# A change to a kernel

A Trainium2 kernel in raw Bass. Each change is traced through the code before it is run; then its result is given, and at the end why.

## The inputs

From the reference program:

~~~python
D_MODEL = 1024
BATCH = 1
SEQ = 128
DEPTH = 1
DEC_BATCH = 1
DEC_SEQ = 256
PAST_LEN = 128
GRID_W = 64
GLA_HEADS = 4
GLA_DK = 128
GLA_DV = 256
GLA_QK = GLA_HEADS * GLA_DK
GLA_VW = GLA_HEADS * GLA_DV
GLA_RANK = 16
GLA_TAU = 16.0
CHUNK = 64
DIFF_HEADS = 8
DIFF_DH = 64
DIFF_QK = DIFF_HEADS * 2 * DIFF_DH
DIFF_VW = DIFF_HEADS * 2 * DIFF_DH
Q_BLOCK = 128
ROPE_BASE = 10000.0
ROPE_AXIS_DIM = DIFF_DH // 2
N_EXPERTS = 16
EXPERT_FF = 2816
CAPACITY_FACTOR = 2
EPS = 1e-6
IN_SIZES = (GLA_QK, GLA_QK, GLA_VW, GLA_VW, GLA_RANK, GLA_RANK, DIFF_QK, DIFF_QK, DIFF_VW, D_MODEL, D_MODEL)
IN_WIDTH = 2 * GLA_QK + 2 * GLA_VW + 2 * GLA_RANK + 2 * DIFF_QK + DIFF_VW + 2 * D_MODEL
kernel_name = 'hybrid_gla_diffattn_ec_dit_step'
~~~

The reference program's inputs, by name, type and shape:

~~~text
x_prompt: float32 [1, 128, 1024]
x_sample: float32 [1, 256, 1024]
cache_diff_k: float32 [1, 1, 128, 8, 2, 64]
cache_diff_v: float32 [1, 1, 128, 8, 128]
state_gla_fwd: float32 [1, 1, 4, 128, 256]
state_gla_bwd: float32 [1, 1, 4, 128, 256]
c: float32 [1, 1024]
c_ctx: float32 [1024]
w_mod: float32 [1, 1024, 6144]
b_mod: float32 [1, 6144]
w_in: float32 [1, 1024, 8224]
w_alpha_f: float32 [1, 16, 512]
b_alpha_f: float32 [1, 512]
w_alpha_b: float32 [1, 16, 512]
b_alpha_b: float32 [1, 512]
gla_norm_g: float32 [1, 256]
w_proj_a: float32 [1, 1024, 1024]
lambda_q1: float32 [1, 64]
lambda_k1: float32 [1, 64]
lambda_q2: float32 [1, 64]
lambda_k2: float32 [1, 64]
subln_g: float32 [1, 128]
w_proj_b: float32 [1, 1024, 1024]
w_out: float32 [1, 1024, 1024]
ln1_g: float32 [1, 1024]
ln1_b: float32 [1, 1024]
w_router: float32 [1, 1024, 16]
w_exp_gate: float32 [1, 16, 1024, 2816]
w_exp_up: float32 [1, 16, 1024, 2816]
w_exp_down: float32 [1, 16, 2816, 1024]
ln2_g: float32 [1, 1024]
ln2_b: float32 [1, 1024]
~~~

## The kernel

This version passes the check below. Parts that the changes do not touch are left out, as marked.

~~~python
from collections import namedtuple
from contextlib import ExitStack
import numpy as np
import concourse.bass as bass
from concourse import mybir
ALU = mybir.AluOpType
ACT = mybir.ActivationFunctionType
AX = mybir.AxisListType
F32 = mybir.dt.float32
I32 = mybir.dt.int32
U32 = mybir.dt.uint32
F32R = mybir.dt.float32r
P = 128
D = 1024
KT = D // P
SEQ, DEC, PAST = 128, 256, 128
T = (SEQ + DEC) // P
NT = T * P
BANK = 512
GRID_W = 64
GH, DK, DV, RANK, CHUNK = 4, 128, 256, 16, 64
NCH = NT // CHUNK
GLA_TAU = 16.0
AH, DH = 8, 64
NKEY = NT + PAST
LAM_INIT = 0.8 - 0.6
ROPE_HALF = DH // 4
NE, FF = 16, 2816
CAP_C, CAP_L = 2 * SEQ // NE, 2 * DEC // NE
SLOT = 64
LAT0, CTX0, END0 = 0, CAP_L, CAP_L + CAP_C
# ... lines 32 to 37 left out
ORDER = (1, 2, 0)
# ... lines 39 to 45 left out
PAIR = [n % 2 for n in range(WO_FIRST)] + [2, 0]
# ... lines 47 to 58 left out
HALF_MAJOR = [(n, h) for h in range(2) for n in range(T)]
# ... lines 60 to 79 left out
J_PB = _out_jobs("pb", "pb", HALF_MAJOR)
# ... lines 81 to 89 left out
GLA_UPD = {0: [(0, 0), (0, 1), (1, 1), (1, 0)], 1: [(0, 2), (0, 3), (0, 4), (1, 5), (1, 4), (1, 3)]}
ATT_ITEMS = [(t, h) for t in range(T) for h in range(AH)]
F_HT, F_QT, F_KT, F_OA, F_OD = ((KT * f, KT) for f in range(5))
F_M, F_H2 = ((5 * KT + 2 * T * f, 2 * T) for f in range(2))
# ... lines 94 to 115 left out
QUARTER = 2 * FF
RING = 6 * QUARTER
FT = FF // (2 * P)
# ... lines 119 to 121 left out
FCH = [(0, 4), (4, 8), (8, 11)]
UNIT = T * D
WS0 = RING - WSLOTS * KT * BANK
def trunk_layer(nc, x_prompt, x_sample, cache_k, cache_v, st_f, st_b, c, c_ctx, w_mod, b_mod, w_in,
# ... lines 126 to 128 left out
    mods = nc.dram_tensor("mods", (2, 6, D), F32, kind="Internal").ap()
    with ExitStack() as ctx:
# ... lines 131 to 133 left out
        def sem(name):
            return ctx.enter_context(nc.semaphore(name))
# ... lines 136 to 149 left out
        X, H, O1, O2, O3, O4 = (sb(n, [P, UNIT]) for n in ("X", "H", "O1", "O2", "O3", "O4"))
# ... lines 151 to 154 left out
        banks = ctx.enter_context(nc.psum_tensor("banks", [P, 8, BANK], F32))
        ident = kf[:, 0:P]
# ... lines 157 to 159 left out
        def s(name, a=0, b=None):
            lo, hi = SM[name]
            return sm[:, lo + a:(lo + b if b is not None else hi)]
        def rows(t):
            return t.rearrange("p (t d) -> p t d", t=T)
        def reg(a, n):
            return ring[:, a:a + n]
# ... lines 167 to 185 left out
        x_r, xn = rows(X[:]), rows(O2[:])
# ... lines 187 to 210 left out
        SV = [B[:, i * 1536:(i + 1) * 1536].rearrange("p (u v) -> p u v", v=DV) for i in range(2)]
        eb = s("eb").rearrange("p (w c) -> p w c", w=2)
        o_a = rows(O1[:])
        qd, kd, vd = rows(O3[:]), rows(O4[:]), rows(O2[:])
        qT = cols(reg(0, UNIT))
        kT = reg(UNIT, AH * NKEY).rearrange("p (h n) -> p h n", n=NKEY)
        vc = reg(7168, D)
        kc = reg(8192, D)
        rope_tmps = [A[:, 1024 + i * 256:1280 + i * 256] for i in range(4)]
        pp = [[Dm[:, (i * 4 + q) * 384:(i * 4 + q + 1) * 384] for q in range(4)] for i in range(2)]
        o_d = rows(O3[:])
        ra, ga, gb = rows(E), rows(O4[:]), rows(reg(0, UNIT))
        merged = rows(reg(UNIT, UNIT))
# ... lines 224 to 234 stand in the diff
        r0 = 2 * D + KT * NE
        aff = O3[:, r0:r0 + T * NE].rearrange("p (t e) -> p t e", t=T)
        rst = O3[:, r0 + 48:r0 + 64]
        slots = O1[0:NE, D + 384:D + 512]
        gates = O1[0:NE, D + 512:D + 640]
        idxu = O1[0:NE, D + 640:D + 704].bitcast(U32)
        idxT, gateT = H[:, 704:720], H[:, 720:736]
        slot_bc = H[:, 1024:1024 + NE * SLOT].rearrange("p (e s) -> p e s", e=NE)
        g2s, l2g, l2b = (O1[:, i * D:(i + 1) * D] for i in range(3))
        hid = O2[:, 0:HALF]
# ... lines 245 to 256 stand in the diff
            r = GLA_UPD[q][u][1] % 2
            n = sum(1 for w, ch in GLA_UPD[q][:u] if ch % 2 == r)
            b = 4 + r if n < 2 else 6 - 4 * r
            return banks[:, b, (n % 2) * DV:(n % 2 + 1) * DV]
# ... lines 261 to 297 left out
        job_done = sem("job_done")
        job_out = {"a": sem("job_copied_by_scalar"), "v": sem("job_copied_by_vector")}
        tb_done = sem("turned")
# ... lines 301 to 329 left out
        att_ocp = sem("att_outputs_copied")
        od_sq = sem("att_deviations")
        gates_on = sem("gates_on")
        oa_g = sem("gla_gated")
# ... lines 334 to 347 stand in the diff
        rt_aff = sem("router_probs")
        rt_tr = sem("router_probs_turned")
        rt_slots = sem("slots_ready")
        rt_lat = sem("latent_slots_ready")
# ... lines 352 to 355 left out
        rt_tt = sem("slots_turned")
        rt_cols = sem("slot_columns_ready")
        land_g = [sem(f"gate_quarter{i}_loaded") for i in range(4)]
        land_u = [sem(f"up_quarter{i}_loaded") for i in range(4)]
        land_d = [sem(f"down_group{i}_loaded") for i in range(4)]
        gate_used = sem("gate_quarters_used")
        up_used = sem("up_quarters_used")
# ... lines 363 to 370 stand in the diff
        hidt_cp = sem("hidden_turned_copied")
        y_cp = sem("expert_out_copied")
        comb_done = sem("combined")
        acc_done = sem("accumulated")
# ... lines 375 to 401 left out
        def wait_high_slot(eng, n):
            if n < 2:
                eng.wait_ge(mod0_used, 4 * n + 4)
            elif n == WO_FIRST:
                eng.wait_ge(job_done, J_PA[-1] + 1)
            else:
                eng.wait_ge(job_done, last_job_of(before_in_pair(n)[-1]) + 1)
        gate_v = [w_gate[0], w_up[0]]
        @block.sync
        def _(sp):
# ... lines 412 to 414 left out
            sp.dma_start(x_r[:, 0, :], x_prompt[0]).then_inc(ld_x[0], 16)
            sp.dma_start(x_r[:, 1:3, :], x_sample[0].rearrange("(t p) d -> p t d", p=P)).then_inc(ld_x[1], 16)
            for k in range(KT):
                sp.dma_start(wslot[k // 2].rearrange("p k n -> p (k n)")[:, k % 2 * 2 * D:(k % 2 + 1) * 2 * D],
                             w_mod[0, k * P:(k + 1) * P, 0:2 * D]).then_inc(ld_mod0[k], 16)
            sp.dma_start(wab, w_in[0].rearrange("(k p) n -> p k n", p=P)[:, :, C_AB:C_AB + 2 * RANK]).then_inc(ld_ab, 16)
            def load_chunk(n):
                if n < 2:
                    sp.wait_ge(mod0_used, 4 * n + 2)
                elif n == WO_FIRST:
                    sp.wait_ge(job_done, J_PA[-1] + 1)
                else:
                    sp.wait_ge(low_used, before_in_pair(n)[-1] + 1)
                dst = wslot[2 * PAIR[n]] if PAIR[n] < 2 else reg(4 * UNIT, KT * BANK).rearrange("p (k n) -> p k n", k=KT)
                sp.dma_start(dst, w_chunk(n)).then_inc(wsem[PAIR[n]], 16)
            def load_pieces(i0, i1):
                for i in range(i0, i1):
# ... lines 432 to 434 left out
                    sp.dma_start(piece[i % 2], w_mod[0, k * P:(k + 1) * P, 2 * D * (b + 1):2 * D * (b + 2)]).then_inc(ld_piece[i % 2], 16)
# ... lines 436 to 469 left out
            for q in range(2, 4):
                sp.wait_ge(gate_used, q - 1)
                load_quarter(1, q)
            for g in range(4):
                if g == 0:
                    sp.wait_ge(gate_used, 4)
                else:
                    sp.wait_ge(up_used, min(g, 2))
                down(0, g)
            with sp.Fori(1, NE) as e:
                for q, (used, n) in enumerate(((up_used, 1), (up_used, 0), (down_used, 3), (down_used, 2))):
                    sp.wait_ge(used, e * 4 - n)
                    sp.dma_start(quarter(q), gate_up(0, e, q)).then_inc(land_g[q], 16)
                for q, (used, n) in enumerate(((down_used, -1), (down_used, 0), (gate_used, 1), (gate_used, 2))):
                    sp.wait_ge(used, e * 4 + n)
                    sp.dma_start(quarter((4 + q) % 6), gate_up(1, e, q)).then_inc(land_u[q], 16)
                for g, (used, n) in enumerate(((gate_used, 4), (up_used, 1), (up_used, 2), (up_used, 2))):
                    sp.wait_ge(used, e * 4 + n)
                    down(e, g)
            for t in range(T):
                sp.wait_ge(f_ready, t + 1)
                dst = y_prompt[0] if t == 0 else y_sample[0, (t - 1) * P:t * P, :]
                sp.dma_start(dst, x_r[:, t, :]).then_inc(stored, 16)
# ... lines 493 to 496 left out
        def _(pool):
# ... lines 498 to 507 left out
            pool.dma_start(resetm, k_r[0:1].to_broadcast((P, NT))).then_inc(ld_small, 16)
# ... lines 509 to 511 left out
            for i, v in enumerate((lq1, lk1, lq2, lk2)):
                pool.dma_start(lamv[:, i * DH:(i + 1) * DH], v.to_broadcast((P, DH))).then_inc(ld_small, 16)
# ... lines 514 to 524 left out
            for h in range(GH):
                i = 2 * h
                pool.wait_ge(gla_s, 10 * h + 4)
                for w, dst in enumerate((new_f, new_b)):
                    pool.dma_start(dst[0, 0, h], SV[i % 2][:, 2 * w + 1, :]).then_inc(gla_st, 16)
# ... lines 530 to 538 left out
            pool.wait_ge(od_rs, 1)
            for t in range(T):
                v = o_d[:, t, :].rearrange("p (h v) -> p h v", h=AH)
                pool.tensor_tensor(v, v, s("eb", AH * t, AH * t + AH)[:, :, None].to_broadcast((P, AH, P)), ALU.mult).then_inc(od_g, 1)
# ... lines 543 to 567 stand in the diff
            pool.wait_ge(rt_all, 1)
            pool.dma_start(l2g, ln2_g.to_broadcast((P, D))).then_inc(ld_end, 16)
            pool.dma_start(l2b, ln2_b.to_broadcast((P, D))).then_inc(ld_end, 16)
        @block.tensor
        def _(pe):
            turned = [0]
            def batch(srcs):
                b = turned[0]
                if b >= 2:
                    pe.wait_ge(tb_out[b % 2], (b - 2) // 2 + 1)
                for i, src in enumerate(srcs):
                    x = pe.transpose(banks[:, 2 + b % 2, i * P:(i + 1) * P], src, ident)
                x.then_inc(tb_done, 1)
                turned[0] += 1
            def job(j, k0=0, k1=KT):
# ... lines 583 to 597 left out
                else:
                    a_hi, a_lo = {"pa": (oaT_high, oaT_low), "pb": (odT_high, odT_low),
                                  "wo": (mT_high, mT_low)}.get(kind, (hT_high, hT_low))
                    last = j == last_job_of(chunk)
# ... lines 602 to 623 left out
                if k1 == KT:
                    x.then_inc(job_done, 1)
# ... lines 626 to 642 left out
            pe.transpose(banks[:, 4, 0:16], crow_s, ident[0:16, 0:16]).then_inc(c_turned, 1)
# ... lines 644 to 698 left out
            def gla_out(i):
# ... lines 700 to 706 left out
                for a, t in enumerate(GLA_TILES[q]):
# ... lines 708 to 710 left out
                    pe.matmul(out, AS[i % 2][:, a, :], va[:, t, h * DV:(h + 1) * DV], start=True, stop=False,
                              skip_group_check=True)
# ... lines 713 to 800 left out
            def turn_half(src, n, b):
                t = ORDER[n]
                batch([src[:, t, k * P:(k + 1) * P] for k in range(4 * b, 4 * b + 4)])
            def turn_tile(src, n):
                for b in range(2):
                    turn_half(src, n, b)
            for n, j in enumerate(J_PB):
                job(j)
# ... lines 809 to 820 stand in the diff
                t = ORDER[n]
                pe.wait_ge(rt_aff, n + 1)
                pe.transpose(lat_probs[:, (t - 1) * P:t * P] if t else context_probs, aff[:, t, :], ident).then_inc(rt_tr, 1)
            wait_tile(pe, F_M, 0)
            job(J_WO[0])
            wait_job_copied(pe, J_PB[-1])
            turn_tile(merged, 2)
            job(J_WO[1])
            wait_tile(pe, F_M, 1)
            job(J_WO[2])
            job(J_WO[3])
# ... lines 832 to 873 stand in the diff
                                  start=True, stop=True)
                x.then_inc(rt_all, 1)
            def rows_so_far(ns):
                for n in ns:
# ... lines 878 to 914 stand in the diff
                wd = reg(DOWN0, FF // P * D).rearrange("p (i w d) -> p i w d", w=2, d=D)
# ... lines 916 to 921 stand in the diff
                            for w in range(2):
# ... lines 923 to 934 stand in the diff
            expert(NE - 1, last=True)
        def wait_turned(eng, b):
            eng.wait_ge(tb_done, b + 1)
        def family_copies(eng, f, copy, parity, beside=None):
            for k in range(parity, KT, 2):
                wait_turned(eng, f[0] + k)
                copy(k, banks[:, 2 + k % 2, :]).then_inc(tb_out[parity], 1)
                if beside:
                    beside(k)
        def tile_copy(eng, f, n, dst, copy, parity):
            t = ORDER[n]
            wait_turned(eng, f[0] + 2 * n + parity)
            copy(dst[:, 4 * parity:4 * parity + 4, t * P:(t + 1) * P],
                 banks[:, 2 + parity, :].rearrange("p (k n) -> p k n", n=P)).then_inc(tb_out[parity], 1)
        @block.scalar
        def _(act):
            steps = [0]
            def link(x):
                steps[0] += 1
                x.then_inc(a_chain, 1)
                act.wait_ge(a_chain, steps[0])
            def cp(out, in_, scale=1.0):
                return act.activation(out, in_, ACT.Copy, scale=scale)
            def job_copy(j):
                kind, chunk, i, half, who = JOBS[j]
                assert who == "a"
                act.wait_ge(job_done, j + 1)
# ... lines 962 to 964 left out
                else:
                    dst = {"va": va, "qd": qd, "kd": kd, "vd": vd, "ra": ra, "ga": ga, "gb": gb}[kind]
# ... lines 967 to 973 left out
            def split_high(n, k0=0, k1=KT):
# ... lines 975 to 977 left out
                for k in range(k0, k1):
                    cp(w_high_of(n, k), w_raw(n, k)).then_inc(w_high, 1)
# ... lines 980 to 1008 left out
            cp(modrow[0], banks[:, 6, :]).then_inc(mod_copied, 1)
# ... lines 1010 to 1074 left out
            for i in range(n + 2):
                if i < n:
                    exps(i)
                if 1 <= i <= n:
                    nk = 1 if ATT_ITEMS[i - 1][0] == 0 else 3
                    act.wait_ge(att_t, i)
                    cp(pp[(i - 1) % 2][3][:, 0:nk * P], banks[:, 6, 0:nk * P]).then_inc(att_tcp, 1)
# ... lines 1082 to 1090 left out
            act.activation(s("eb", 24, 48), s("eb", 0, 24), ACT.Sqrt, scale=1.0 / (2 * DH), bias=s("eps")).then_inc(od_sq, 1)
# ... lines 1092 to 1104 left out
            act.activation(O4[:], O4[:], ACT.Sigmoid).then_inc(gates_on, 1)
# ... lines 1106 to 1109 left out
            def merged_high(n):
                t = ORDER[n]
                for parity in range(2):
                    wait_turned(act, F_M[0] + 2 * n + parity)
                    cp(mT_high[:, 4 * parity:4 * parity + 4, t * P:(t + 1) * P],
                       banks[:, 2 + parity, :].rearrange("p (k n) -> p k n", n=P)).then_inc(mt_high, 1)
            for n in range(T):
                merged_high(n)
            def router_exps(n):
                t = ORDER[n]
                act.wait_ge(rt_max, n + 1)
                act.activation(aff[:, t, :], banks[:, 4 + t, 0:NE], ACT.Exp, bias=rst[:, 3 + t:4 + t],
                               accum_out=rst[:, 6 + t:7 + t]).then_inc(rt_exp, 1)
            def times_alpha(n):
                t = ORDER[n]
                act.activation(x_r[:, t, :], x_r[:, t, :], ACT.Copy, scale=ALPHA).then_inc(acc_done, 2)
            def x1_dev(n, m):
# ... lines 1127 to 1157 stand in the diff
            def expert(e):
                act.wait_ge(gate_used, e * 4 + 4)
                for b, (i0, i1) in enumerate(FCH):
                    act.activation(hid[:, i0 * P:i1 * P], banks[:, b, 0:(i1 - i0) * P], ACT.Silu).then_inc(silu_done, 1)
                for b, (i0, i1) in enumerate(FCH):
                    act.wait_ge(hidt_done, e * 3 + b + 1)
# ... lines 1164 to 1173 stand in the diff
        @block.vector
        def _(dve):
            steps = [0]
            def note(x):
                steps[0] += 1
                return x.then_inc(v_chain, 1)
            def settle():
                dve.wait_ge(v_chain, steps[0])
            def link(x):
                note(x)
                settle()
            def half_stats(t, w, src=x_r):
                bn = s("bn").rearrange("p (t w n) -> p t w n", t=T, n=6)
                note(dve.bn_stats(bn[:, t, w, :], src[:, t, w * BANK:(w + 1) * BANK]))
            def stats(t, src=x_r, ws=(0, 1)):
# ... lines 1189 to 1193 left out
            def rstd(t):
                link(dve.reciprocal(s("rstd", t, t + 1), s("std", t, t + 1)))
            def affine(dst, t, g, b, src=x_r, cs=slice(0, D)):
                link(dve.scalar_tensor_tensor(out=dst[:, t, cs], in0=src[:, t, cs], scalar=s("mv", 2 * t, 2 * t + 1), in1=g[:, cs],
                                              op0=ALU.subtract, op1=ALU.mult))
                return dve.scalar_tensor_tensor(out=dst[:, t, cs], in0=dst[:, t, cs], scalar=s("rstd", t, t + 1), in1=b[:, cs],
                                                op0=ALU.mult, op1=ALU.add)
            def job_copy(j):
                kind, chunk, i, half, who = JOBS[j]
                assert who == "v"
                dve.wait_ge(job_done, j + 1)
                b = banks[:, j % 2, :]
                cs = slice(half * BANK, (half + 1) * BANK)
# ... lines 1207 to 1224 left out
                else:
                    if kind == "ga":
                        dve.wait_ge(kv_stored, 32)
                    dst = {"vd": vd, "ra": ra, "ga": ga}[kind]
# ... lines 1229 to 1242 left out
            for t in range(T):
                dve.tensor_scalar(xn[:, t, :], x_r[:, t, :], s("mv", 2 * t, 2 * t + 1), s("rstd", t, t + 1),
                                  ALU.subtract, ALU.mult).then_inc(xn_ready, 1)
# ... lines 1246 to 1309 left out
            full = (P, GH * NCH, CHUNK)
# ... lines 1311 to 1334 left out
            def rope(key, half):
                src, jobs = {"q": (qd, J_QD), "k": (kd, J_KD)}[key]
                for t in (1, 2):
# ... lines 1338 to 1340 left out
                    cs = ropec[:, t - 1][:, None].to_broadcast((P, AH, 2, ROPE_HALF))
# ... lines 1342 to 1351 left out
            for i, (h, q) in enumerate(GLA_ITEMS):
# ... lines 1353 to 1369 left out
                for u, (w, ch) in enumerate(GLA_UPD[q]):
                    up = gla_up(q, u)
                    dst = SV[i % 2][:, u, :]
                    first = u % len([x for x in GLA_UPD[q] if x[0] == w]) == 0
# ... lines 1374 to 1392 left out
            def neg_max(i):
# ... lines 1394 to 1400 left out
                dve.tensor_scalar(s("nb", m, m + 2), s("mx", m, m + 2), -DH ** -0.5, None, ALU.mult).then_inc(att_nb, 1)
            def difference(i):
# ... lines 1403 to 1412 left out
                dve.scalar_tensor_tensor(out=pd, in0=p0, scalar=s("rs", m, m + 1), in1=p1, op0=ALU.mult,
                                         op1=ALU.add).then_inc(att_pd, 1)
# ... lines 1415 to 1428 left out
            for t in range(T):
                dve.tensor_tensor(o_a[:, t, :], o_a[:, t, :], ra[:, t, :], ALU.mult).then_inc(oa_g, 1)
            family_copies(dve, F_OA, lambda k, b: dve.tensor_scalar(oaT[:, k, :], b[:, 0:NT], s("gla_g", k % 2, k % 2 + 1), None, ALU.mult), 1,
                          lambda k: split(15, k - 1, k + 1))
            def split_columns(kind, k):
# ... lines 1434 to 1438 left out
                dve.tensor_tensor(low[:, k:k + 2, :], src[:, k:k + 2, :], high[:, k:k + 2, :].bitcast(F32),
                                  ALU.subtract).then_inc(o_split[kind], 1)
# ... lines 1441 to 1444 left out
            for n, j in enumerate(J_PA):
# ... lines 1446 to 1454 left out
            def merged_low(n):
                t = ORDER[n]
                for parity in range(2):
                    dve.wait_ge(mt_high, 2 * n + parity + 1)
                    ks = slice(4 * parity, 4 * parity + 4)
                    dve.tensor_tensor(mT_low[:, ks, t, :], banks[:, 2 + parity, :].rearrange("p (k n) -> p k n", n=P),
                                      mT_high[:, ks, t * P:(t + 1) * P].bitcast(F32), ALU.subtract).then_inc(tb_out[parity], 1)
# ... lines 1462 to 1470 stand in the diff
                    split(20)
                else:
                    merged_low(n - T - 1)
                    split(21, KT // 2 * (n - T - 1), KT // 2 * (n - T))
            dve.wait_ge(ld_x2, 32)
            def softmax_max(n):
                t = ORDER[n]
                dve.wait_ge(rt_log, n + 1)
                dve.tensor_reduce(rst[:, 3 + t:4 + t], banks[:, 4 + t, 0:NE], AX.X, ALU.max, negate=True).then_inc(rt_max, 1)
            def softmax_scale(n):
                t = ORDER[n]
                dve.wait_ge(rt_exp, n + 1)
                link(dve.reciprocal(rst[:, 9 + t:10 + t], rst[:, 6 + t:7 + t]))
                dve.tensor_scalar(aff[:, t, :], aff[:, t, :], rst[:, 9 + t:10 + t], None, ALU.mult).then_inc(rt_aff, 1)
            def layer_norms(n, between):
                t = ORDER[n]
                stats(t).then_inc(x1_var[0], 1)
                dve.wait_ge(x1_std[0], n + 1)
                rstd(t)
                link(affine(x_r, t, l1g, l1b))
# ... lines 1491 to 1493 left out
                rstd(t)
                dve.tensor_scalar(s("nmr", t, t + 1), s("mv", 2 * t, 2 * t + 1), s("rstd", t, t + 1), -1.0,
                                  ALU.mult, ALU.mult).then_inc(x1_ready, 1)
            def best(probs, s0, r, rounds):
                v = gates[:, s0 + 8 * r:s0 + 8 * r + 8]
                link(dve.max(v, probs))
                note(dve.max_index(idxu[:, s0 + 8 * r:s0 + 8 * r + 8], v, probs))
                settle()
                if r < rounds - 1:
                    link(dve.match_replace(probs, v, probs, -1.0))
# ... lines 1504 to 1510 stand in the diff
            note(dve.memset(slots, -1.0))
            note(dve.memset(gates, 0.0))
            t = ORDER[2]
# ... lines 1514 to 1536 stand in the diff
            best(lat_probs, LAT0, 1, CAP_L // 8)
            softmax_scale(2)
            best(lat_probs, LAT0, 2, CAP_L // 8)
            best(lat_probs, LAT0, 3, CAP_L // 8)
            dve.tensor_scalar(slots[:, LAT0:LAT0 + CAP_L], idxu[:, LAT0:LAT0 + CAP_L], float(SEQ), None, ALU.add).then_inc(rt_lat, 1)
            dve.wait_ge(rt_tr, 3)
            best(context_probs, CTX0, 0, CAP_C // 8)
            def first_selection(t):
                s0 = LAT0 if t else CTX0
                dve.tensor_scalar(sel[:, t, :], banks[:, 1, s0:s0 + CAP_L], iota_c[:, t:t + 1], None, ALU.is_equal).then_inc(sel_ready, 1)
# ... lines 1547 to 1549 left out
            best(context_probs, CTX0, 1, CAP_C // 8)
            dve.tensor_copy(slots[:, CTX0:CTX0 + CAP_C], idxu[:, CTX0:CTX0 + CAP_C]).then_inc(rt_ctx, 1)
            dve.wait_ge(rt_first, 2)
            first_selection(0)
            dve.wait_ge(rt_lat, 1)
# ... lines 1555 to 1562 stand in the diff
            dve.wait_ge(rt_cols, 2)
            dve.wait_ge(ld_g2, 64)
            dve.wait_ge(acc_done, 6)
            def at(e):
# ... lines 1567 to 1574 stand in the diff
                    dve.wait_ge(rt_bc, 2)
                    for t in (1, 2, 0):
# ... lines 1577 to 1599 stand in the diff
            expert(NE - 1, last=True)
            sums = banks[:, 0:2 * T, :].rearrange("p (t w) n -> p t (w n)", t=T)
            dve.wait_ge(ld_end, 32)
            def final(t):
                dve.wait_ge(f_std, t + 1)
                rstd(t)
                affine(x_r, t, l2g, l2b, sums).then_inc(f_ready, 1)
            for t in range(T):
                dve.wait_ge(comb_done, 6 * (NE - 1) + 2 * t + 2)
# ... lines 1609 to 1633 left out
~~~

## The check

Each version is built for the chip and then run in the instruction-level simulator with its race detector on. The run must end, and the outputs must be finite and agree with the reference within bounds. A version can fail by a data race, a semaphore race, a deadlock, NaN or inf, wrong values, a read of memory that it has not written, or a refusal by the build. The simulator fills memory that was never written with NaN and refuses most reads of bytes that still belong to an earlier tile.

## Change 1, to the kernel above

~~~diff
--- before.py
+++ after.py
@@ -224,11 +224,13 @@
         oaT, odT = cols(E), cols(O2[:])
         mT_high, mT_low = cols(H_r[:]), O4_r[:].rearrange("p (t k n) -> p k t n", t=T, n=P)
         g1b = O1[:, 0:2 * D].rearrange("p (g d) -> p g d", g=2)
-        l1g, l1b = O1[:, 2 * D:3 * D], O2[:, 0:D]
-        sh2b = O2[:, D:3 * D].rearrange("p (g d) -> p g d", g=2)
-        sc2b = O3[:, 0:2 * D].rearrange("p (g d) -> p g d", g=2)
+        l1g, l1b = O1[:, 2 * D:3 * D], O3[:, 0:D]
+        wrg = O3[:, D:D + 2 * KT * NE].rearrange("p (g k e) -> p g k e", g=2, k=KT)
         wr = O3[:, 2 * D:2 * D + KT * NE].rearrange("p (k e) -> p k e", k=KT)
         iota_r = O3[:, 2560:2560 + NT]
+        sc2k, sc2n, sh2k, sh2n = (O3[:, 2944 + 16 * i:2960 + 16 * i].rearrange("p (g k) -> p g k", g=2) for i in range(4))
+        sc2x, sh2x = (O3[:, 3008 + 16 * i:3024 + 16 * i].rearrange("p (i w g) -> p i w g", i=4, w=2) for i in range(2))
+        sc2x_m, sh2x_m = (x.rearrange("p i w g -> p (i w) g") for x in (sc2x, sh2x))
         h2 = rows(O4[:])
         lat_probs, context_probs = banks[0:NE, 7, 0:DEC], banks[0:NE, 5, 0:SEQ]
         h2T = cols(H[:])
@@ -245,12 +247,12 @@
         hidT = O2[:, HALF:2 * HALF].rearrange("p (i n) -> p i n", n=P)
         sel = O2[:, 2 * HALF:2 * HALF + T * CAP_L].rearrange("p (t s) -> p t s", t=T)
         hid_cols = hid.rearrange("p (n i) -> p i n", i=FT)
-        h2_cols = O4[:].rearrange("p (t k n) -> p t k n", t=T, k=KT)
         def h2_half(t, w):
-            return h2_cols[:, t, 4 * w:4 * w + 4, :]
-        def in_columns(row, w):
-            return row.rearrange("p (n k) -> p k n", k=KT)[:, 4 * w:4 * w + 4, :]
-        xeT = O3[:, BANK:2 * BANK].rearrange("p (k s) -> p k s", k=KT)
+            return h2[:, t, :].rearrange("p (n w k) -> p n w k", w=2, k=4)[:, :, w, :]
+        xe = O3[:, 0:BANK]
+        xe_cols = xe.rearrange("p (n k) -> p k n", k=4)
+        xeT = O3[:, BANK:2 * BANK].rearrange("p (m s) -> p m s", m=KT)
+        xeT_g = O3[:, BANK:2 * BANK].rearrange("p (m g s) -> p m g s", m=KT, g=2)
         yrow = O3[:, 2 * BANK:4 * BANK]
         selT = O3[:, 4 * BANK:4 * BANK + NT]
         def gla_up(q, u):
@@ -334,14 +336,13 @@
         od_rs = sem("att_norms")
         od_g = sem("att_normalised")
         bc_loaded = sem("broadcast_rows_loaded")
-        bc_late = sem("last_broadcast_rows_loaded")
         x1_var = [sem("x1_variances"), sem("h2_variances")]
         x1_std = [sem("x1_deviations"), sem("h2_deviations")]
         x1_ready = sem("x1_and_its_norms")
         h2_norm = sem("h2_normalised_by_scalar")
-        h2_scaled = sem("h2_halves_scaled")
+        h2_first = sem("last_h2_first_half")
         x_scaled = sem("x_scaled")
-        h2_ready = [sem(f"h2_tile{n}_ready") for n in range(T)]
+        mod2_cols = sem("second_mod_columns_ready")
         rt_log = sem("router_logits")
         rt_max = sem("router_neg_max")
         rt_exp = sem("router_exps")
@@ -363,8 +364,12 @@
         down_used = sem("down_groups_used")
         sel_ready = sem("selection_ready")
         selT_ready = sem("combination_ready")
-        xet_done = sem("expert_columns_done")
-        xet_cp = sem("expert_columns_copied")
+        xe_done = sem("expert_rows_gathered")
+        xe_cp = sem("expert_rows_copied")
+        xet_done = sem("expert_columns_turned")
+        xet_scaled = sem("expert_columns_scaled")
+        xet_cp = sem("expert_columns_ready")
+        up_block = sem("up_blocks_done")
         silu_done = sem("gate_silu")
         hid_done = sem("hidden_ready")
         hidt_done = sem("hidden_turned")
@@ -543,25 +548,16 @@
             pool.wait_ge(mod_stored, 16 * 8)
             pool.wait_ge(kv_stored, 32)
             pool.wait_ge(tb_done, F_OD[0] + F_OD[1])
+            pool.dma_start(l1g, ln1_g.to_broadcast((P, D))).then_inc(bc_loaded, 16)
+            pool.dma_start(l1b, ln1_b.to_broadcast((P, D))).then_inc(bc_loaded, 16)
             for g in range(2):
                 pool.dma_start(g1b[:, g, :], mods[g, 2:3].to_broadcast((P, D))).then_inc(bc_loaded, 16)
-                pool.dma_start(sc2b[:, g, :], mods[g, 4:5].to_broadcast((P, D))).then_inc(bc_loaded, 16)
-            pool.dma_start(l1g, ln1_g.to_broadcast((P, D))).then_inc(bc_loaded, 16)
-            pool.dma_start(wr, w_router[0].rearrange("(p k) e -> p k e", p=P)).then_inc(bc_loaded, 16)
+            pool.dma_start(wr, w_router[0].rearrange("(k p) e -> p k e", p=P)).then_inc(bc_loaded, 16)
             pool.dma_start(iota_r, k_r[1:2].to_broadcast((P, NT))).then_inc(bc_loaded, 16)
-            pool.wait_ge(job_done, J_PB[-1] + 1)
-            for g in range(2):
-                pool.dma_start(sh2b[:, g, :], mods[g, 3:4].to_broadcast((P, D))).then_inc(bc_late, 16)
-            pool.dma_start(l1b, ln1_b.to_broadcast((P, D))).then_inc(bc_late, 16)
-            for n in range(2):
-                t = ORDER[n]
-                g = min(t, 1)
-                pool.wait_ge(h2_norm, n + 1)
-                for w in range(2):
-                    dst = h2_half(t, w)
-                    pool.tensor_tensor(dst, dst, in_columns(sc2b[:, g, :], w), ALU.mult).then_inc(h2_scaled, 1)
-                    pool.wait_ge(h2_scaled, 2 * n + w + 1)
-                    pool.tensor_tensor(dst, dst, in_columns(sh2b[:, g, :], w), ALU.add).then_inc(h2_ready[n], 1)
+            for q, near, far in ((4, sc2k, sc2n), (3, sh2k, sh2n)):
+                pool.dma_start(near, mods[:, q].rearrange("g (p k) -> p g k", k=KT)).then_inc(bc_loaded, 16)
+                for g in range(2):
+                    pool.dma_start(far[:, g, :], mods[g, q].rearrange("(k p) -> p k", p=P)).then_inc(bc_loaded, 16)
             wait_job_copied(pool, J_WO[-1])
             for p0, g in ((0, 1), (CAP_L, 0), (SLOT, 1), (SLOT + CAP_L, 0)):
                 pool.dma_start(g2s[p0:p0 + 32], mods[g, 5:6].to_broadcast((32, D))).then_inc(ld_g2, 16)
@@ -809,12 +805,17 @@
                 if n > T:
                     wait_job_copied(pe, J_PB[n - 1])
                     turn_tile(merged, n - T - 1)
+            def shift_logits(n):
+                t = ORDER[n]
+                for k in range(KT):
+                    pe.matmul(banks[:, 4 + t, 0:NE], sh2n[:, min(t, 1), k:k + 1].to_broadcast((P, P)), wr[:, k, :],
+                              start=(k == 0), stop=False)
             def logits(n, b):
                 t = ORDER[n]
                 pe.wait_ge(tb_out[b], F_H2[0] // 2 + n + 1)
                 for k in range(4 * b, 4 * b + 4):
-                    x = pe.matmul(banks[:, 4 + t, 0:NE], h2T[:, k, t * P:(t + 1) * P], wr[:, k, :],
-                                  start=(k == 0), stop=(k == KT - 1))
+                    x = pe.matmul(banks[:, 4 + t, 0:NE], h2T[:, k, t * P:(t + 1) * P], wrg[:, min(t, 1), k, :],
+                                  start=False, stop=(k == KT - 1))
                 if b:
                     x.then_inc(rt_log, 1)
             def turn_probs(n):
@@ -832,42 +833,50 @@
             wait_tile(pe, F_M, 2)
             job(J_WO[4])
             job(J_WO[5])
-            pe.wait_ge(h2_ready[0], 2)
-            turn_tile(h2, 0)
+            pe.wait_ge(mod2_cols, 2)
+            for n in range(T):
+                shift_logits(n)
+            for n in range(2):
+                pe.wait_ge(h2_norm, n + 1)
+                turn_tile(h2, n)
+                for b in range(2):
+                    logits(n, b)
+            turn_probs(0)
+            pe.wait_ge(h2_first, 1)
+            turn_half(h2, 2, 0)
+            pe.wait_ge(h2_norm, 3)
+            turn_half(h2, 2, 1)
+            turn_probs(1)
             for b in range(2):
-                logits(0, b)
-            for n in (1, 2):
-                for b in range(2):
-                    pe.wait_ge(h2_ready[n], b + 1)
-                    turn_half(h2, n, b)
-                    if n == 2 and b:
-                        turn_probs(0)
-                    logits(n, b)
-            turn_probs(1)
+                logits(2, b)
             turn_probs(2)
             wait_job_copied(pe, J_WO[-1])
             def one_expert(e):
                 return ident[0:NE, e:e + 1].to_broadcast((NE, P))
-            def gather(k, ts):
-                s0 = k % 4 * SLOT + (LAT0 if ts[0] else CTX0)
+            def gather(ts):
                 for t in ts:
-                    x = pe.matmul(banks[:, 6 + k // 4, s0:s0 + CAP_L], h2_cols[:, t, k, :], sel[:, t, :],
-                                  start=(t == ts[0]), stop=(t == ts[-1]))
+                    s0 = LAT0 if t else CTX0
+                    for w in range(2):
+                        x = pe.matmul(banks[64 * w + s0:64 * w + s0 + CAP_L, 3, :], sel[:, t, :], h2_half(t, w),
+                                      start=(t < 2), stop=(t != 1))
                 return x
+            def turn_expert(n):
+                pe.wait_ge(xe_cp, n)
+                for i in range(4):
+                    x = pe.transpose(banks[:, 4, i * P:(i + 1) * P], xe_cols[:, i, :], ident)
+                x.then_inc(xet_done, 1)
             pe.wait_ge(rt_lat, 1)
             pe.matmul(banks[:, 1, 0:CAP_L], one_expert(0), slots[:, 0:CAP_L], start=True, stop=True).then_inc(rt_first, 1)
             pe.wait_ge(sel_ready, 2)
-            for k in range(KT):
-                gather(k, (1, 2))
+            gather((1, 2))
             pe.wait_ge(rt_ctx, 1)
             pe.matmul(banks[:, 1, CAP_L:SLOT], one_expert(0), slots[:, CAP_L:SLOT], start=True, stop=True).then_inc(rt_first, 1)
             pe.wait_ge(sel_ready, 3)
-            for k in range(KT):
-                x = gather(k, (0,))
-            x.then_inc(xet_done, 1)
+            gather((0,)).then_inc(xe_done, 1)
+            turn_expert(1)
             pe.wait_ge(rt_slots, 2)
-            pe.transpose(banks[:, 3, 0:NE], slots, ident[0:NE, 0:NE])
-            pe.transpose(banks[:, 3, NE:2 * NE], gates, ident[0:NE, 0:NE]).then_inc(rt_tt, 1)
+            pe.transpose(banks[:, 5, 0:NE], slots, ident[0:NE, 0:NE])
+            pe.transpose(banks[:, 5, NE:2 * NE], gates, ident[0:NE, 0:NE]).then_inc(rt_tt, 1)
             def broadcast_slots():
                 for e in range(NE):
                     x = pe.matmul(banks[:, 6 + e // 8, e % 8 * SLOT:(e % 8 + 1) * SLOT], one_expert(e), slots[:, 0:SLOT],
@@ -878,37 +887,62 @@
                     t, dc = divmod(n, 2)
                     pe.matmul(banks[:, n, :], ident, x_r[:, t, dc * BANK:(dc + 1) * BANK],
                               start=True, stop=False, skip_group_check=True)
+            def combine(e, ns):
+                for n in ns:
+                    t, dc = divmod(n, 2)
+                    if n >= 3:
+                        pe.wait_ge(acc_done, e * 6 + (6 + n - 2))
+                    pe.matmul(banks[:, 3 + n % 3, :], selT[:, t * P:(t + 1) * P], yrow[:, dc * BANK:(dc + 1) * BANK],
+                              start=True, stop=True).then_inc(comb_done, 1)
+            def block_products(m, q, kk, b):
+                w4 = reg(((4 * m + q) % 6) * QUARTER, QUARTER).rearrange("p (k m w) -> p k w m", k=2, w=2)
+                k = 2 * q + kk
+                i0, i1 = FCH[b]
+                for w in range(2):
+                    x = pe.matmul(banks[64 * w:64 * w + 64, 3 * m + b, 0:(i1 - i0) * P], xeT[:, 2 * (k % 4) + k // 4, :],
+                                  w4[:, kk, w, i0 * P:i1 * P], start=(k == 0), stop=(k == KT - 1))
+                return x
             def expert(e, first=False, last=False):
-                if not first:
-                    pe.wait_ge(sel_ready, e * T + T)
-                    for k in range(KT):
-                        gather(k, (1, 2))
-                        x = gather(k, (0,))
-                    x.then_inc(xet_done, 1)
-                pe.wait_ge(xet_cp, 2 * e + 2)
+                pe.wait_ge(xet_cp, e + 1)
+                for q in range(4):
+                    pe.wait_ge(land_g[q], e * 16 + 16)
+                    for kk in range(2):
+                        for b in range(len(FCH)):
+                            x = block_products(0, q, kk, b)
+                    x.then_inc(gate_used, 1)
+                    if first:
+                        if q == 1:
+                            broadcast_slots()
+                    elif q == 0:
+                        pe.wait_ge(selT_ready, e)
+                        pe.wait_ge(y_cp, e * 2)
+                        combine(e - 1, range(3))
+                    elif q == 1:
+                        combine(e - 1, range(3, 6))
+                if first:
+                    pe.wait_ge(rt_cols, 2)
                 pe.wait_ge(acc_done, e * 6 + 6)
-                for m, (land, used) in enumerate(((land_g, gate_used), (land_u, up_used))):
-                    for q in range(4):
-                        pe.wait_ge(land[q], e * 16 + 16)
-                        w4 = reg(((4 * m + q) % 6) * QUARTER, QUARTER).rearrange("p (k m w) -> p k w m", k=2, w=2)
-                        for kk in range(2):
-                            k = 2 * q + kk
-                            for b, (i0, i1) in enumerate(FCH):
-                                for w in range(2):
-                                    x = pe.matmul(banks[64 * w:64 * w + 64, 3 * m + b, 0:(i1 - i0) * P],
-                                                  xeT[:, k, :],
-                                                  w4[:, kk, w, i0 * P:i1 * P], start=(k == 0), stop=(k == KT - 1))
-                        x.then_inc(used, 1)
-                    if first and m == 0:
-                        broadcast_slots()
-                        pe.wait_ge(rt_cols, 2)
-                pe.wait_ge(hid_done, e * 3 + 3)
+                for q in range(3):
+                    pe.wait_ge(land_u[q], e * 16 + 16)
+                    for kk in range(2):
+                        for b in range(len(FCH)):
+                            x = block_products(1, q, kk, b)
+                    x.then_inc(up_used, 1)
+                pe.wait_ge(land_u[3], e * 16 + 16)
+                for b in range(len(FCH)):
+                    for kk in range(2):
+                        x = block_products(1, 3, kk, b)
+                    x.then_inc(up_used if b == 2 else up_block, 1)
                 for b, (i0, i1) in enumerate(FCH):
+                    pe.wait_ge(hid_done, e * 3 + b + 1)
                     for i in range(i0, i1):
                         x = pe.transpose(banks[:, b, (i - i0) * P:(i - i0 + 1) * P], hid_cols[:, i, :], ident)
                     x.then_inc(hidt_done, 1)
                 if last:
                     rows_so_far(range(3, 6))
+                else:
+                    pe.wait_ge(sel_ready, e * T + 2 * T)
+                    gather((1, 0, 2)).then_inc(xe_done, 1)
                 pe.wait_ge(hidt_cp, e * 3 + 3)
                 if first:
                     pe.wait_ge(rt_bc, 2)
@@ -916,6 +950,8 @@
                 for g, (i0, i1) in enumerate(DOWN_GROUPS):
                     if last and g == 1:
                         rows_so_far(range(3))
+                    if g == 1 and not last:
+                        turn_expert(e + 2)
                     pe.wait_ge(land_d[g], e * 16 + 16)
                     for i in range(i0, i1):
                         for dc in range(2):
@@ -923,12 +959,13 @@
                                 x = pe.matmul(banks[64 * w:64 * w + 64, 6 + dc, :], hidT[:, i, 64 * w:64 * w + 64],
                                               wd[:, i, w, dc * BANK:(dc + 1) * BANK], start=(i == 0), stop=(i == FT - 1))
                     x.then_inc(down_used, 1)
-                pe.wait_ge(selT_ready, e + 1)
-                pe.wait_ge(y_cp, e * 2 + 2)
-                for t in range(T):
-                    for dc in range(2):
-                        pe.matmul(banks[:, 2 * t + dc, :], selT[:, t * P:(t + 1) * P], yrow[:, dc * BANK:(dc + 1) * BANK],
-                                  start=not last, stop=True, skip_group_check=last).then_inc(comb_done, 1)
+                if last:
+                    pe.wait_ge(selT_ready, e + 1)
+                    pe.wait_ge(y_cp, e * 2 + 2)
+                    for t in range(T):
+                        for dc in range(2):
+                            pe.matmul(banks[:, 2 * t + dc, :], selT[:, t * P:(t + 1) * P], yrow[:, dc * BANK:(dc + 1) * BANK],
+                                      start=False, stop=True, skip_group_check=True).then_inc(comb_done, 1)
             expert(0, first=True)
             with pe.Fori(1, NE - 1) as e:
                 expert(e)
@@ -1127,31 +1164,36 @@
                 t = ORDER[n]
                 act.wait_ge(x1_var[m], n + 1)
                 act.activation(s("std", t, t + 1), s("mv", 2 * t + 1, 2 * t + 2), ACT.Sqrt, bias=s("eps")).then_inc(x1_std[m], 1)
-            for n in range(2):
+            def normalised(n, cs=slice(0, D)):
                 t = ORDER[n]
-                x1_dev(n, 0)
-                x1_dev(n, 1)
                 act.wait_ge(x1_ready, n + 1)
-                act.activation(h2_cols[:, t], x_r[:, t, :].rearrange("p (n k) -> p k n", k=KT), ACT.Identity, scale=s("rstd", t, t + 1),
+                act.activation(h2[:, t, cs], x_r[:, t, cs], ACT.Identity, scale=s("rstd", t, t + 1),
                                bias=s("nmr", t, t + 1)).then_inc(h2_norm, 1)
+            x1_dev(0, 0)
+            x1_dev(0, 1)
+            normalised(0)
+            x1_dev(1, 0)
             for parity in range(2):
                 tile_copy(act, F_H2, 0, h2T, cp, parity)
+            x1_dev(1, 1)
+            normalised(1)
+            tile_copy(act, F_H2, 1, h2T, cp, 0)
             x1_dev(2, 0)
-            for parity in range(2):
-                tile_copy(act, F_H2, 1, h2T, cp, parity)
+            tile_copy(act, F_H2, 1, h2T, cp, 1)
             x1_dev(2, 1)
+            normalised(2, slice(BANK, D))
             router_exps(0)
-            for parity in range(2):
-                tile_copy(act, F_H2, 2, h2T, cp, parity)
             router_exps(1)
+            tile_copy(act, F_H2, 2, h2T, cp, 1)
             router_exps(2)
-            act.wait_ge(h2_norm, 2)
-            times_alpha(0)
-            times_alpha(1)
-            act.wait_ge(h2_ready[2], 2)
-            times_alpha(2)
-            act.wait_ge(xet_done, 1)
-            cp(xeT[:, 0:4, :], banks[:, 6, 0:4 * SLOT].rearrange("p (k s) -> p k s", s=SLOT)).then_inc(xet_cp, 1)
+            act.wait_ge(h2_norm, 3)
+            act.wait_ge(h2_first, 1)
+            for n in range(T):
+                times_alpha(n)
+            def rows_copied(n):
+                act.wait_ge(xe_done, n)
+                cp(xe, banks[:, 3, :]).then_inc(xe_cp, 1)
+            rows_copied(1)
             act.wait_ge(rt_all, 1)
             for w in range(2):
                 cp(slot_bc[:, 8 * w:8 * w + 8, :], banks[:, 6 + w, :].rearrange("p (e s) -> p e s", s=SLOT)).then_inc(rt_bc, 1)
@@ -1164,10 +1206,11 @@
                     act.activation(hidT[:, i0:i1, :], banks[:, b, 0:(i1 - i0) * P].rearrange("p (i n) -> p i n", n=P),
                                    ACT.Copy).then_inc(hidt_cp, 1)
             expert(0)
-            with act.Fori(1, NE) as e:
-                act.wait_ge(xet_done, e + 1)
-                act.activation(xeT[:, 0:4, :], banks[:, 6, 0:4 * SLOT].rearrange("p (k s) -> p k s", s=SLOT), ACT.Copy).then_inc(xet_cp, 1)
+            rows_copied(2)
+            with act.Fori(1, NE - 1) as e:
                 expert(e)
+                rows_copied(e + 2)
+            expert(NE - 1)
             for t in range(T):
                 act.wait_ge(f_var, t + 1)
                 act.activation(s("std", t, t + 1), s("mv", 2 * t + 1, 2 * t + 2), ACT.Sqrt, bias=s("eps")).then_inc(f_std, 1)
@@ -1462,9 +1505,14 @@
             for n, j in enumerate(J_PB):
                 job_copy(j)
                 if n == 0:
-                    dve.wait_ge(bc_loaded, 112)
+                    dve.wait_ge(bc_loaded, 192)
                     for g in range(2):
-                        note(dve.tensor_scalar(sc2b[:, g, :], sc2b[:, g, :], 1.0, None, ALU.add))
+                        note(dve.tensor_scalar(sc2n[:, g, :], sc2n[:, g, :], 1.0, None, ALU.add))
+                        dve.tensor_scalar(sc2x[:, :, :, 1 - g], sc2k[:, g, :].rearrange("p (w i) -> p i w", w=2), 1.0, None, ALU.add)
+                        dve.tensor_copy(sh2x[:, :, :, 1 - g], sh2k[:, g, :].rearrange("p (w i) -> p i w", w=2))
+                    settle()
+                    for g in range(2):
+                        dve.tensor_tensor(wrg[:, g], wr, sc2n[:, g, :, None].to_broadcast((P, KT, NE)), ALU.mult).then_inc(mod2_cols, 1)
                 elif n < T:
                     split(19, KT // 2 * (n - 1), KT // 2 * n)
                 elif n == T:
@@ -1504,7 +1552,6 @@
             job_copy(J_WO[0])
             merged_low(2)
             job_copy(J_WO[1])
-            dve.wait_ge(bc_late, 48)
             layer_norms(0, J_WO[2])
             job_copy(J_WO[3])
             layer_norms(1, J_WO[4])
@@ -1514,23 +1561,21 @@
             half_stats(t, 0)
             job_copy(J_WO[5])
             stats(t, ws=(1,)).then_inc(x1_var[0], 1)
+            softmax_max(0)
             dve.wait_ge(x1_std[0], 3)
             rstd(t)
             link(affine(x_r, t, l1g, l1b))
             stats(t).then_inc(x1_var[1], 1)
-            softmax_max(0)
+            softmax_max(1)
             dve.wait_ge(x1_std[1], 3)
             rstd(t)
-            g = min(t, 1)
-            for w in range(2):
-                dst = h2_half(t, w)
-                link(dve.scalar_tensor_tensor(out=dst, in0=in_columns(x_r[:, t, :], w), scalar=s("mv", 2 * t, 2 * t + 1),
-                                              in1=in_columns(sc2b[:, g, :], w), op0=ALU.subtract, op1=ALU.mult))
-                dve.scalar_tensor_tensor(out=dst, in0=dst, scalar=s("rstd", t, t + 1), in1=in_columns(sh2b[:, g, :], w),
-                                         op0=ALU.mult, op1=ALU.add).then_inc(h2_ready[2], 1)
+            dve.tensor_scalar(s("nmr", t, t + 1), s("mv", 2 * t, 2 * t + 1), s("rstd", t, t + 1), -1.0,
+                              ALU.mult, ALU.mult).then_inc(x1_ready, 1)
+            dve.tensor_scalar(h2[:, t, 0:BANK], x_r[:, t, 0:BANK], s("mv", 2 * t, 2 * t + 1), s("rstd", t, t + 1),
+                              ALU.subtract, ALU.mult).then_inc(h2_first, 1)
             softmax_scale(0)
-            softmax_max(1)
             softmax_scale(1)
+            tile_copy(dve, F_H2, 2, h2T, dve.tensor_copy, 0)
             dve.wait_ge(rt_tr, 2)
             best(lat_probs, LAT0, 0, CAP_L // 8)
             softmax_max(2)
@@ -1555,8 +1600,14 @@
             dve.wait_ge(rt_ctx, 1)
             dve.tensor_copy(slots[:, SLOT:2 * SLOT], slots[:, 0:SLOT]).then_inc(rt_slots, 1)
             dve.tensor_copy(gates[:, SLOT:2 * SLOT], gates[:, 0:SLOT]).then_inc(rt_slots, 1)
-            dve.wait_ge(xet_done, 1)
-            dve.tensor_copy(xeT[:, 4:8, :], banks[:, 7, 0:4 * SLOT].rearrange("p (k s) -> p k s", s=SLOT)).then_inc(xet_cp, 1)
+            def expert_columns(n):
+                dve.wait_ge(xet_done, n)
+                turned = banks[:, 4, :].rearrange("p (m g s) -> p m g s", m=KT, g=2)
+                full = (P, KT, 2, CAP_L)
+                dve.tensor_tensor(xeT_g, turned, sc2x_m[:, :, :, None].to_broadcast(full), ALU.mult).then_inc(xet_scaled, 1)
+                dve.wait_ge(xet_scaled, n)
+                dve.tensor_tensor(xeT_g, xeT_g, sh2x_m[:, :, :, None].to_broadcast(full), ALU.add).then_inc(xet_cp, 1)
+            expert_columns(1)
             dve.wait_ge(rt_tt, 1)
             dve.tensor_copy(idxT, banks[:, 3, 0:NE]).then_inc(rt_cols, 1)
             dve.tensor_copy(gateT, banks[:, 3, NE:2 * NE]).then_inc(rt_cols, 1)
@@ -1567,8 +1618,11 @@
                 return slice(e, e + 1) if isinstance(e, int) else bass.ds(e, 1)
             def expert(e, first=False, last=False):
                 if not first:
-                    dve.wait_ge(xet_done, e + 1)
-                    dve.tensor_copy(xeT[:, 4:8, :], banks[:, 7, 0:4 * SLOT].rearrange("p (k s) -> p k s", s=SLOT)).then_inc(xet_cp, 1)
+                    for n in range(2 * T):
+                        t, dc = divmod(n, 2)
+                        dve.wait_ge(comb_done, e * 6 + n - 5)
+                        dst = x_r[:, t, dc * BANK:(dc + 1) * BANK]
+                        dve.tensor_tensor(dst, dst, banks[:, 3 + n % 3, :], ALU.add).then_inc(acc_done, 1)
                 dve.tensor_scalar(selT, iota_r, idxT[:, at(e)], gateT[:, at(e)],
                                   ALU.is_equal, ALU.mult).then_inc(selT_ready, 1)
                 if not last:
@@ -1577,23 +1631,20 @@
                         s0 = LAT0 if t else CTX0
                         dve.tensor_scalar(sel[:, t, :], slot_bc[:, at(e + 1), s0:s0 + CAP_L].rearrange("p e s -> p (e s)"),
                                           iota_c[:, t:t + 1], None, ALU.is_equal).then_inc(sel_ready, 1)
-                dve.wait_ge(up_used, e * 4 + 4)
                 for b, (i0, i1) in enumerate(FCH):
+                    if b < 2:
+                        dve.wait_ge(up_block, e * 2 + b + 1)
+                    else:
+                        dve.wait_ge(up_used, e * 4 + 4)
                     dve.wait_ge(silu_done, e * 3 + b + 1)
                     dve.tensor_tensor(hid[:, i0 * P:i1 * P], hid[:, i0 * P:i1 * P], banks[:, 3 + b, 0:(i1 - i0) * P],
                                       ALU.mult).then_inc(hid_done, 1)
+                if not last:
+                    expert_columns(e + 2)
                 dve.wait_ge(down_used, e * 4 + 4)
                 for dc in range(2):
                     cs = slice(dc * BANK, (dc + 1) * BANK)
                     dve.tensor_tensor(yrow[:, cs], banks[:, 6 + dc, :], g2s[:, cs], ALU.mult).then_inc(y_cp, 1)
-                if last:
-                    return
-                for t in range(T):
-                    for dc in range(2):
-                        n = 2 * t + dc
-                        dve.wait_ge(comb_done, e * 6 + n + 1)
-                        dst = x_r[:, t, dc * BANK:(dc + 1) * BANK]
-                        dve.tensor_tensor(dst, dst, banks[:, n, :], ALU.add).then_inc(acc_done, 1)
             expert(0, first=True)
             with dve.Fori(1, NE - 1) as e:
                 expert(e)
~~~

### Trace

1. Hunks in order.
 - Views: `l1b` moves to `O3[:, 0:D]`. `wrg` takes O3 1024:1280, small column views take 2944:3040, and `xe` takes 0:512. `h2` becomes row-ordered.
 - Semaphores: `bc_late`, `h2_scaled` and `h2_ready` go. `h2_first`, `mod2_cols`, `xe_*`, `xet_scaled` and `up_block` come.
 - Pool: twelve loads on `bc_loaded`, and the h2 arithmetic is removed.
 - PE: `shift_logits` is added, and `logits` uses `wrg`. `gather` writes bank 3 and `turn_expert` writes bank 4. The slot and gate transposes move from bank 3 to bank 5. `combine` is delayed by one expert into banks 3 to 5, and the up products are split per block.
 - ACT: new normalisation order, and `rows_copied`.
 - DVE: modulation columns, `h2_first`, `expert_columns`, and accumulation at the head of the next expert.

2. Pool count. l1g, l1b, two g1b, wr and iota make 6. Each of two `q` has one `near` and two `far`, which makes 6 more. 12·16 = 192 matches `wait_ge(bc_loaded, 192)`. The O3 loads follow `tb_done` reaching `F_OD[0] + F_OD[1]`, after the turning of `o_d`; `l1b` no longer lies over `odT` in O2, so dropping the wait on `J_PB[-1]` loses nothing.

3. O3 layout. wr 2048:2176, aff 2176:2224, rst 2224:2240, iota 2560:2944, columns 2944:3008, sc2x and sh2x 3008:3040, under UNIT 3072. The ranges are disjoint. `yrow` (1024:2048) and `selT` (2048:2432) later cover wrg, wr, aff and rst, whose last readers precede.

4. Does the router order deadlock? PE `turn_probs(0)` needs `rt_aff` 1, so DVE `softmax_scale(0)`, so ACT `router_exps(0)`, which follows `normalised(2, ...)`. That needs `x1_ready` 3, and so `x1_std[1]` 3 from `x1_dev(2, 1)`, behind `tile_copy(act, F_H2, 1, h2T, cp, 1)`, which needs only `turn_tile(h2, 1)`. That turn precedes `turn_probs(0)` on PE. Then `turn_half(h2, 2, 0)` waits `h2_first`, which DVE posts before `softmax_scale(0)`. `softmax_max(1)` needs `rt_log` 2, available after ACT's second copy of tile 1. No cycle.

5. Shift seeding. `shift_logits` starts banks 4 to 6 with `start=(k == 0)`, and `logits` continues with `start=False`. `mod2_cols` 2 follows DVE's wait on all loads, so wr and sh2n have landed. The operands are SBUF reads and a PSUM output, and the algebra shift·W + norm·(1+scale)·W holds.

6. Gather. CAP_L is 32, so the outputs start at partitions 0, 32, 64 and 96, each one quadrant. For order (1, 0, 2), t=1 starts the latent quadrant, t=0 starts the context quadrant and t=2 adds to latent. The Trainium skill's PSUM page says that `first_mm` clears bits per bank and 32-partition quadrant, so the t=0 start leaves the latent partial sum alone. All 128 partitions and 512 columns of bank 3 are written.

7. Loop counts. `sel_ready` after DVE expert e is 3 + 3(e+1), matching PE `e * T + 2 * T` (6 at e=0). Trip e=1: `combine(0, range(3))` gives comb_done 1 to 3; DVE waits `6 + n - 5`, that is 1 at n=0. Its add makes acc_done 7; PE at n=3 waits 0+6+1 = 7. PE before the up products waits 12 and DVE reaches 12. Middle trip e=8: DVE waits 43 at n=0, after 7·6 = 42. Last: 90 earlier combines plus 2t+2 meets `6 * (NE - 1) + 2 * t + 2`. `up_block` gives two per expert, agreeing with `e * 2 + b + 1`.

8. Bank reuse in the loop. Bank 3 is gathered only after `hid_done` 3e+3; `rows_copied` then reads it, and `turn_expert` waits `xe_cp` before bank 4. The next `expert` waits `xet_cp`, so `combine` into banks 3 to 5 follows those readers. Closed.

9. The moved transposes. PE now writes `pe.transpose(banks[:, 5, 0:NE], slots, ...)` and `pe.transpose(banks[:, 5, NE:2 * NE], gates, ...).then_inc(rt_tt, 1)`. Who reads bank 5 for them? The DVE lines after `dve.wait_ge(rt_tt, 1)` are context, unchanged: `dve.tensor_copy(idxT, banks[:, 3, 0:NE])` and `dve.tensor_copy(gateT, banks[:, 3, NE:2 * NE])`. They still read bank 3.

10. What is in bank 3 then? Expert 0's `gather((1, 2))` and `gather((0,))` wrote all of it; nothing overwrites it before the up products, which sit behind `pe.wait_ge(rt_cols, 2)`. So idxT receives columns 0:16 of gathered normalised activations, and gateT columns 16:32.

11. Could this show as a race or NaN? PE's gather precedes `rt_tt` on PE, ACT's read of bank 3 precedes `xe_cp`, which PE awaits before the transposes, and the next write awaits `rt_cols`. The read is ordered, and every byte was written and finite. Bank 5's own earlier reader, `best(context_probs, ...)`, precedes `rt_slots`. No race and no unwritten read.

12. Effect. `selT` is `(iota_r == idxT) * gateT`. The index column is now a real-valued activation instead of a token number, so equality with an integer position almost never holds (an exact zero, from an empty slot, would match one token with a zero gate). Every expert's combination matrix is thus practically zero, and all sixteen experts' outputs vanish from x_r. Outputs stay finite after the last norm.

13. Weighing: the orderings and counts traced close; the stale bank 3 read is certain on every schedule and is met with no earlier stop found. The forecast is that the run ends with finite outputs lacking the expert contribution, outside the reference bounds.

Verdict before the run: it gives wrong values (chance of passing: 3 in 100).

### Result

The version failed with a data race.

~~~text
RaceCondition: Single-core race (core 0)
READ(O2) without proper synchronization with prior op WRITE(O2) which is Activation instruction #420, but this READ is only synchronized with Activation instructions through #419.
Prior Instruction I-6067 : ACT Activation out=[dt.float32@O2_set+512:[[3072, 128], [1, 512]]] in=[dt.float32@banks_set+512:[[4096, 128], [1, 512]], 0, 1, 0] func=ActivationFunctionType.Silu  update:S[gate_silu]++1
Current Instruction I-4850 :  PE Matmult wait:S[hidden_ready]>=1 out=[dt.float32@banks_set:[[4096, 128], [1, 128]]] in=[dt.float32@kf_set:[[259, 128], [1, 128]], dt.float32@O2_set:[[3072, 128], [11, 128]]] start_tensor_calc=True stop_tensor_calc=True is_transpose=True tile_size=(128, 128) tile_position=(0, 0) 
~~~

## Trying a fix

PE's transpose waits only `hidden_ready` >= 1 and reads O2 with step 11, while ACT's Silu #420 writes O2 from column 512; ACT is ordered only through #419. `hid_cols` is `hid.rearrange("p (n i) -> p i n", i=FT)` and FT is 2816 / 256 = 11, so `hid_cols[:, i, :]` takes columns i, i + 11, up to i + 1397, across all three blocks. The change replaced the single wait for `e * 3 + 3` by `pe.wait_ge(hid_done, e * 3 + b + 1)` in the block loop. With this strided view, a repair has to hold the first transpose until all three products are done; the products themselves may stay split per block. Separately, step 9's fault remains: the slot and gate transposes write bank 5, while the DVE copies into `idxT` and `gateT` still read bank 3. Those two reads must follow to bank 5.

~~~diff
--- before.py
+++ after.py
@@ -934,6 +934,6 @@
                         x = block_products(1, 3, kk, b)
                     x.then_inc(up_used if b == 2 else up_block, 1)
+                pe.wait_ge(hid_done, e * 3 + 3)
                 for b, (i0, i1) in enumerate(FCH):
-                    pe.wait_ge(hid_done, e * 3 + b + 1)
                     for i in range(i0, i1):
                         x = pe.transpose(banks[:, b, (i - i0) * P:(i - i0 + 1) * P], hid_cols[:, i, :], ident)
@@ -1610,6 +1610,6 @@
             expert_columns(1)
             dve.wait_ge(rt_tt, 1)
-            dve.tensor_copy(idxT, banks[:, 3, 0:NE]).then_inc(rt_cols, 1)
-            dve.tensor_copy(gateT, banks[:, 3, NE:2 * NE]).then_inc(rt_cols, 1)
+            dve.tensor_copy(idxT, banks[:, 5, 0:NE]).then_inc(rt_cols, 1)
+            dve.tensor_copy(gateT, banks[:, 5, NE:2 * NE]).then_inc(rt_cols, 1)
             dve.wait_ge(rt_cols, 2)
             dve.wait_ge(ld_g2, 64)
~~~

`hid_done` reaches `e * 3 + 3` only after DVE has consumed all three Silu outputs, so every strided column is ordered before the first transpose. DVE needs only `up_block`, `up_used` and `silu_done` for those products, so the wait adds no cycle. Bank 5 is next written by expert 0's up products, behind `rt_cols` 2. The remaining risk is a fault in the later trips that the early stop hid; their printed counts close. Chance of passing: 87 in 100.

The patched version passed the check.

The run confirms that the patched version ends without a race and agrees with the reference; it was not run on a chip. The `hid_done` wait cures the race: with this strided view each transpose needs all three blocks, so no order is surplus. It gives up turning one block while later products are pending; the per-block up products and DVE multiplies stay. Neither edit was tested alone.

## Why change 1 failed

The rule, from the code and the message: where waits alone order a read, as here, they must cover every writer of the bytes read. Before the change the one wait `pe.wait_ge(hid_done, e * 3 + 3)` did so for every column.

The second fault has its own rule, from the code: when a result moves to another bank, its readers must move with it. Before the change the writes and the copies both named bank 3.

On a chip harm follows from the short wait: blocks 1 and 2 need not hold their products when PE reads, as engines synchronise only through semaphores.

The trace in hindsight. No step visited the changed `hid_done` wait against `hid_cols`. Step 1 mentions the up products "split per block", and of the waits per block step 7 checks only those on `up_block`. Step 8 uses `hid_done` 3e+3 for bank 3 without asking which columns each of the three waits releases.

Steps 9 and 10 found a real second fault, which the patched version mends by reading bank 5. Step 11 concluded no race from bank 3 and bank 5 alone, so step 13's "no earlier stop found" ranked wrong values first; the race stops the run in expert 0's transposes, before any output is compared.

Step 12's forecast fits the code: a gathered activation almost never equals an integer exactly, and an empty slot's whole row of bank 3 is zero, so its gate is zero too. No run shows that outcome.

To carry over. When one wait for a whole buffer is split into a wait per block, compute the columns of each read after each wait: a strided view can reach blocks not yet released.
